# A change to a kernel

A Trainium2 kernel in raw Bass. Each change is traced through the code before it is run; then its result is given, and at the end why.

## The inputs

From the reference program:

~~~python
D_MODEL = 2048
BATCH = 1
SEQ = 256
DEPTH = 1
DEC_BATCH = 8
DEC_SEQ = 8
PAST_LEN = 256
PAGE_SIZE = 128
F32 = jnp.float32
N_META = 16
RMS_EPS = 1e-6
M_H = 4
M_DK = 128
M_DV = 256
M_CHUNK = 64
F_BIAS_INIT = 3.0
A_H = 8
A_DH = 128
IDX_H = 16
IDX_D = 64
TOPK_MAX = 256
Q_BLOCK = 128
REL_BUCKETS = 32
REL_MAX_DIST = 128
PEER_H = 8
PEER_DQ = 256
N_KEYS = 128
N_EXPERTS = N_KEYS * N_KEYS
PEER_TOPK = 16
PEER_BLOCK = 128
IN_SPLITS = (M_H * M_DK, M_H * M_DK, M_H * M_DV, M_H * M_DV, M_H, M_H,
             A_H * A_DH, A_H * A_DH, A_H * A_DH, IDX_H * IDX_D, IDX_D, IDX_H)
P_IN = sum(IN_SPLITS)
MIX = M_H * M_DV + A_H * A_DH
kernel_name = 'mlstm_dsa_peer_hybrid_step'
_drawn_inputs = setup_inputs
def setup_inputs(seed: int = 0) -> dict:
    key = jax.random.key(seed)
    ks = jax.random.split(key, 24)
    n_pages = PAST_LEN // PAGE_SIZE
    n_used = DEC_BATCH * n_pages
    n_pool = n_used + max(1, n_used // 4)
    def nrm(k, shape, s):
        return jax.random.normal(k, shape, F32) * s
    page_table = jax.random.permutation(ks[8], n_pool)[:n_used].reshape(DEC_BATCH, n_pages).astype(jnp.int32)
    return {
        'x_prompt': nrm(ks[0], (BATCH, SEQ, D_MODEL), 1.0),
        'x_sample': nrm(ks[1], (DEC_BATCH, DEC_SEQ, D_MODEL), 1.0),
        'cache_k': nrm(ks[2], (DEPTH, n_pool, PAGE_SIZE, A_H, A_DH), 1.0),
        'cache_v': nrm(ks[3], (DEPTH, n_pool, PAGE_SIZE, A_H, A_DH), 1.0),
        'cache_kidx': nrm(ks[4], (DEPTH, n_pool, PAGE_SIZE, IDX_D), 1.0),
        'state_C': nrm(ks[5], (DEPTH, DEC_BATCH, M_H, M_DK, M_DV), 0.1),
        'state_n': nrm(ks[6], (DEPTH, DEC_BATCH, M_H, M_DK), 0.1),
        'state_m': nrm(ks[7], (DEPTH, DEC_BATCH, M_H), 1.0),
        'page_table': page_table,
        'meta_tokens': nrm(ks[9], (N_META, D_MODEL), 1.0),
        'rel_bias': nrm(ks[10], (REL_BUCKETS, A_H), 0.5),
        'final_norm_g': 1.0 + nrm(ks[11], (D_MODEL,), 0.02),
        'norm1_g': 1.0 + nrm(ks[12], (DEPTH, D_MODEL), 0.02),
        'w_in': nrm(ks[13], (DEPTH, D_MODEL, P_IN), D_MODEL ** -0.5),
        'b_i': nrm(ks[14], (DEPTH, M_H), 0.1),
        'b_f': F_BIAS_INIT + nrm(ks[15], (DEPTH, M_H), 0.1),
        'mh_norm_g': 1.0 + nrm(ks[16], (DEPTH, M_H * M_DV), 0.02),
        'w_out': nrm(ks[17], (DEPTH, MIX, D_MODEL), MIX ** -0.5),
        'norm2_g': 1.0 + nrm(ks[18], (DEPTH, D_MODEL), 0.02),
        'peer_wq': nrm(ks[19], (DEPTH, D_MODEL, PEER_H * PEER_DQ), D_MODEL ** -0.5),
        'peer_k1': nrm(ks[20], (DEPTH, PEER_H, N_KEYS, PEER_DQ // 2), (PEER_DQ // 2) ** -0.5),
        'peer_k2': nrm(ks[21], (DEPTH, PEER_H, N_KEYS, PEER_DQ // 2), (PEER_DQ // 2) ** -0.5),
        'peer_u': nrm(ks[22], (DEPTH, N_EXPERTS, D_MODEL), D_MODEL ** -0.5),
        'peer_v': nrm(ks[23], (DEPTH, N_EXPERTS, D_MODEL), PEER_H ** -0.5),
    }
def setup_inputs(seed=0):
    import zlib
    import numpy as np
    out = dict(_drawn_inputs(seed))
    spreads = {}
    factors = {'final_norm_g': 8.423, 'b_f': 8.0, 'mh_norm_g': 3.107, 'norm2_g': 3.274}
    for name, (base, spread) in spreads.items():
        noise = np.random.default_rng([zlib.crc32(name.encode()), seed]).standard_normal(out[name].shape)
        drawn = base * np.exp(spread * noise) if base else spread * noise
        out[name] = __import__('jax').numpy.asarray(drawn.astype(out[name].dtype))
    for name, factor in factors.items():
        out[name] = (out[name] * factor).astype(out[name].dtype)
    return out
~~~

## The kernel

This version passes the check below. Parts that the changes do not touch are left out, as marked.

~~~python
from contextlib import ExitStack
import numpy as np
import concourse.bass as bass
from concourse import mybir
ALU = mybir.AluOpType
ACT = mybir.ActivationFunctionType
F32 = mybir.dt.float32
I32 = mybir.dt.int32
U32 = mybir.dt.uint32
FR = mybir.dt.float32r
AX_X = mybir.AxisListType.X
P = 128
D = 2048
KC = D // P
META, SEQ, SB, ST = 16, 256, 8, 8
TP = META + SEQ
TS = SB * ST
T = TP + TS
N = SEQ + TS
MH, DK, DV = 4, 128, 256
AH, DH = 8, 128
IH, ID = 16, 64
TOPK_P = 64
PAST, PAGE = 256, 128
TOPK_S = (PAST + ST) // 4
KS = PAST + ST
NK = 128
PH, PK = 8, 16
BUCKETS = 32
EPS = 1e-6
NEG = -1.0e30
GONE = -3.0e38
C_MQ, C_MK, C_MV, C_MO = 0, 512, 1024, 2048
C_IG, C_FG = 3072, 3076
C_AQ, C_AK, C_AV, C_IQ, C_IK, C_IW = 3080, 4104, 5128, 6152, 7176, 7240
J_MQ, J_MK, J_MV, J_MO, J_AQ, J_AK, J_AV, J_IQ = 0, 4, 8, 16, 24, 32, 40, 48
NJ = 56
NAT = [(0, 128), (128, 128), (256, 16), (TP, TS)]
XTILES = [(0, 128), (128, 128), (256, 80)]
NTILES = [(0, 128), (128, 128), (256, 64)]
BTW = 400
RW = 528
NU, NV, ND = 6, 6, 8
LAG = 20
HB = 16
LD = 256
SMALL_LOADS = 11
def bucket_of(rel):
    rel = np.maximum(rel, 0)
    half = BUCKETS // 2
    nf = np.maximum(rel, 1).astype(np.float32)
    scale = np.float32(np.log(128 / half))
    large = half + (np.log(nf / np.float32(half)).astype(np.float32) / scale * np.float32(BUCKETS - half)).astype(np.int32)
    return np.where(rel < half, rel, np.minimum(large, BUCKETS - 1))
def constants():
    p = np.arange(P)
    out = {}
    out["ident"] = np.eye(P)
    out["ones"] = np.ones((P, P))
    out["iota"] = np.tile(np.arange(P), (P, 1))
    s = np.arange(TP)
    out["causal_p"] = np.stack([np.where(s[None] <= META + 128 * i + p[:, None], 0, NEG) for i in range(2)], 1).reshape(P, -1)
    t = META + np.arange(SEQ)
    out["decay_p"] = np.stack([np.where(c + p[:, None] <= t[None], 0, NEG) for c, _ in NAT[:3]], 1).reshape(P, -1)
    r = np.arange(TS)
    same = r[:, None] // ST == r[None] // ST
    out["decay_s"] = np.where(same & (r[:, None] <= r[None]), 0, NEG)
    ks = np.arange(KS)
    out["causal_s"] = np.where(ks[None] <= PAST + (r % ST)[:, None], 0, NEG)
    out["head_row"] = (np.arange(MH)[:, None, None] == np.arange(MH)[None, :, None]).repeat(P, 2).reshape(MH, -1)
    out["spread_h"] = np.arange(IH)[:, None] == (p // ST)[None]
    out["same_t"] = (p % ST)[:, None] == np.tile(np.arange(ST), SB)[None]
    ht = np.arange(AH * ST)
    out["pick_b"] = ((r // ST)[:, None, None] == np.arange(SB)[None, :, None]) & ((r % ST)[:, None, None] == (ht % ST)[None, None])
    out["pick_b"] = out["pick_b"].reshape(TS, -1)
    out["flip"] = np.eye(P)[::-1]
    out["flip_t"] = np.kron(np.eye(AH), np.eye(ST)[::-1])
    out["bucket_hot"] = np.arange(BUCKETS)[:, None] == bucket_of(271 - np.arange(RW))[None]
    at, packed, col = {}, [], 0
    for name, a in out.items():
        at[name] = (col, a.shape)
        packed.append(np.pad(a.astype(np.float32), ((0, P - a.shape[0]), (0, 0))))
        col += a.shape[1]
    return at, np.concatenate(packed, 1)
def plan_jobs():
# ... lines 86 to 117 left out
    for i in range(3):
        jobs += [("x2n", i, q) for q in range(4)]
    return {k: n for n, k in enumerate(jobs)}
def build(nc, a, o, consts, const_at):
    JOB = plan_jobs()
    ctx = ExitStack()
    base = 16512
    def at(name, offset, shape, dt=F32):
        return nc.alloc_sbuf_tensor_at(name, shape, dt, offset=base + offset, align_bytes=4)
    def sem(name):
        return ctx.enter_context(nc.semaphore(name))
    U_DR, V_DR = a["peer_u"][0], a["peer_v"][0]
    ROUNDS = [PH * PK, PH * PK, PH * PK // 2]
    FIRST = [0, PH * PK, 2 * PH * PK]
    TOTAL = sum(ROUNDS)
    COLS = [P, P, TS]
    def tail_sync(sp, out, load_weights):
        for q in range(SB):
            evacuated(sp, ("sO", q))
        load_weights(2)
        for n, name in enumerate(("peer_k1", "peer_k2")):
            sp.dma_start(knat[n][:], a[name][0].rearrange("h k d -> k h d")).then_inc(S["knat_in"], 16)
        load_weights(3)
        sp.wait_ge(S["topk_read"], 1)
        g = a["final_norm_g"]
        sp.dma_start(gf[:], bass.AP(tensor=g.tensor, offset=g.offset, ap=[[0, P], [1, D]])).then_inc(S["gf_in"], 16)
        for t, (c, w) in enumerate(NTILES):
            sp.wait_ge(S["y_done"], t + 1)
            dst = o["y_prompt"][0][c:c + w] if t < 2 else o["y_sample"].rearrange("b t d -> (b t) d")
            out(dst, ynat[t][0:w, :])
    def tail_tensor(pe, open_bank, close, flip, norm_sum, weight_loop, loop_read):
# ... lines 149 to 174 left out
        for i in range(3):
            for q in range(4):
                b = open_bank(("x2n", i, q))
                for n in range(4):
                    mm = flip(b[:, n * P:(n + 1) * P], x2[:, 4 * q + n, P * i:P * i + P], P)
                close(mm)
        banks_idle(pe, ("x2n", 2, 3))
        for t, (c, w) in enumerate(NTILES):
            acc = bank[4 * (t % 2):4 * (t % 2) + 4]
            if t == 2:
                pe.wait_ge(S["y_done"], 1)
            for d in range(4):
                for n in range(4):
                    pe.matmul(acc[d][0:w, n * P:(n + 1) * P], h1T[:, 4 * d + n, c:c + w], ident[:], start=(n == 0), stop=False, skip_group_check=True)
            for j in range(ROUNDS[t]):
                r = FIRST[t] + j
                pe.wait_ge(S["diag_done"], r + 1)
                pe.wait_ge(v_in[r % NV], 16 * (r // NV + 1))
                for d in range(4):
                    mm = pe.matmul(acc[d][0:w, :], diag[r % ND][:, 0:w], vslot[r % NV][:, 512 * d:512 * d + 512],
                                   start=False, stop=(j == ROUNDS[t] - 1), skip_group_check=True)
                mm.then_inc(S["acc_done"], 1)
    def tail_scalar(act, link, square_all, root, loop_copy):
        for q in range(4):
            b = take(act, ("k12", q))
            give(nc.scalar.copy(kT12[:, 4 * q:4 * q + 4, :], b[:].rearrange("p (n w) -> p n w", n=4)), ("k12", q))
        act.wait_ge(S["proj_lo"], 2 + 2 * 18)
        act.wait_ge(S["proj_hi"], 2 + 2 * 18)
        square_all(1, h1T, squares2, lambda c: None)
        root(("norm2",), 1, N)
        for k in range(KC):
            act.wait_ge(S["x2_done"], k + 1)
            nc.scalar.copy(x2h[:, k, :], x2[:, k, 0:N]).then_inc(S["x2h_done"], 1)
        loop_copy(3, qqT[:, :, 0:N])
        for i in range(3):
            for q in range(4):
                b = take(act, ("pS", i, q))
                give(nc.scalar.copy(sc[i][:, 4 * q:4 * q + 4, :], b[:].rearrange("p (n w) -> p n w", n=4)), ("pS", i, q))
        for i in range(3):
            for q in range(4):
                b = take(act, ("x2n", i, q))
                give(nc.scalar.copy(x2n[i][:, 512 * q:512 * q + 512], b[:]), ("x2n", i, q))
        def gate_exp(i):
            act.wait_ge(S["best_done"], i + 1)
            nc.scalar.activation(gate[i][:], gate[i][:], ACT.Exp).then_inc(S["gate_exp"], 1)
        def row_scale(t):
            acc, w = bank[4 * (t % 2):4 * (t % 2) + 4], COLS[t]
            act.wait_ge(S["acc_done"], FIRST[t] + ROUNDS[t])
            for d in range(4):
                ins = nc.scalar.activation(ynat[t][0:w, 512 * d:512 * d + 512], acc[d][0:w, :], ACT.Square, accum_out=ssq[0:w, d:d + 1])
            ins.then_inc(S["sums_sq"], 1)
            act.wait_ge(S["sums_ms"], t + 1)
            nc.scalar.activation(ssq[0:w, 0:1], ssq[0:w, 0:1], ACT.Sqrt).then_inc(S["sums_rms"], 1)
        gate_exp(0)
        for t in range(3):
            for h in range(ROUNDS[t] // HB):
                batch = FIRST[t] // HB + h
                cols = slice(HB * h, HB * h + HB)
                act.wait_ge(S["dot_done"], HB * (batch + 1))
                nc.scalar.activation(dots[t % 2][:, cols], dots[t % 2][:, cols], ACT.Gelu).then_inc(S["gelu_done"], 1)
                if t == 0 and h in (1, 4):
                    gate_exp(1 if h == 1 else 2)
                if t and h == 1:
                    row_scale(t - 1)
                act.wait_ge(S["coef_done"], batch + 1)
                for j in range(HB * h, HB * h + HB):
                    r = FIRST[t] + j
                    if r >= ND:
                        act.wait_ge(S["acc_done"], r - ND + 1)
                    src = ident if t < 2 else ident2[:]
                    nc.scalar.activation(diag[r % ND][:, 0:COLS[t]], src, ACT.Copy, scale=coef[t % 2][:, j:j + 1]).then_inc(S["diag_done"], 1)
        row_scale(2)
    def tail_pool(pool):
        evacuated(pool, ("x2n", 2, 3))
        for r in range(TOTAL + LAG):
            if r < TOTAL:
                t = 0 if r < FIRST[1] else 1 if r < FIRST[2] else 2
                if r == FIRST[t]:
                    pool.wait_ge(S["e_done"], t + 1)
                rows_ = expert2 if t == 2 else expert[t]
                if r >= NU:
                    pool.wait_ge(S["dot_done"], r - NU + 1)
                nc.gpsimd.indirect_dma_start(out=uslot[r % NU][:], out_offset=None, in_=U_DR,
                                             in_offset=bass.IndirectOffsetOnAxis(ap=rows_[:, r - FIRST[t]:r - FIRST[t] + 1], axis=0)).then_inc(u_in[r % NU], 16)
            if r >= LAG:
                v = r - LAG
                t = 0 if v < FIRST[1] else 1 if v < FIRST[2] else 2
                rows_ = expert2 if t == 2 else expert[t]
                if v >= NV:
                    pool.wait_ge(S["acc_done"], v - NV + 1)
                nc.gpsimd.indirect_dma_start(out=vslot[v % NV][:], out_offset=None, in_=V_DR,
                                             in_offset=bass.IndirectOffsetOnAxis(ap=rows_[:, v - FIRST[t]:v - FIRST[t] + 1], axis=0)).then_inc(v_in[v % NV], 16)
    def tail_vector(dve, link, mean, loop_copy):
        for q in range(SB):
            evacuated(dve, ("sO", q))
        with dve.Fori(0, 4) as i:
            for c in range(4):
                dve.wait_ge(S["proj_mm"], i * 4 + (14 * 4 + 5 + c))
                dst = xT[:, bass.ds(i * 4 + c, 1), META:T]
                nc.vector.tensor_tensor(dst, dst, bank[c][:, 0:N].rearrange("p (a n) -> p a n", a=1), ALU.add)\
                    .then_inc(S["proj_lo" if c < 2 else "proj_hi"], 1)
        dve.wait_ge(S["proj_lo"], 2 + 2 * 18)
        dve.wait_ge(S["proj_hi"], 2 + 2 * 18)
# ... lines 278 to 292 left out
        def candidates(i, k):
            if k % 4 == 0:
                evacuated(dve, ("pS", i, k // 4))
            for r in range(2):
                top = best[:, k, 8 * r:8 * r + 8]
                link(nc.vector.max(top, sc[i][:, k, :]))
                link(nc.vector.max_index(besti[:, k, 8 * r:8 * r + 8], top, sc[i][:, k, :]))
                if r == 0:
                    link(nc.vector.match_replace(sc[i][:, k, :], top, sc[i][:, k, :], GONE))
        def pair_sums(i):
            evacuated(dve, ("pS", 2, 3))
            cview = cand[:].rearrange("p h (k j) -> p h k j", k=PK)
            link(nc.vector.tensor_tensor(cview, rows4(side(best, 0)), cols4(side(best, 1)), ALU.add))
            link(nc.vector.tensor_copy(bestf[:], besti[:]))
        def best_pairs(i, h):
            for r in range(2):
                top = sums[:, h, 8 * r:8 * r + 8]
                link(nc.vector.max(top, cand[:, h, :]))
                link(nc.vector.max_index(pair[:, h, 8 * r:8 * r + 8], top, cand[:, h, :]))
                if r == 0:
                    link(nc.vector.match_replace(cand[:, h, :], top, cand[:, h, :], GONE))
        def places(i):
            nc.vector.tensor_tensor(gate[i][:], sums[:], sums[:, :, 0:1].to_broadcast([P, PH, PK]), ALU.subtract).then_inc(S["best_done"], 1)
            link(nc.vector.tensor_scalar(place[:, 0], pair[:], 4, None, ALU.logical_shift_right))
            link(nc.vector.tensor_scalar(place[:, 1], pair[:], 15, None, ALU.bitwise_and))
            link(nc.vector.tensor_copy(placef[:], place[:]))
        def key_of(n):
            link(nc.vector.tensor_tensor(equal[:], rows4(placef[:, n]), cols4(iota[:, 0:PK].rearrange("p (h k) -> p h k", h=1).to_broadcast([P, PH, PK])), ALU.is_equal))
            link(nc.vector.tensor_tensor(equal[:], equal[:], cols4(side(bestf, n)), ALU.mult))
            link(nc.vector.tensor_reduce(slot[:, n, :].rearrange("p (h k) -> p h k", h=PH), equal[:], AX_X, ALU.add))
        def gates_and_rows(i):
            link(nc.vector.scalar_tensor_tensor(expert[i][:], slot_of[i][:, 0, :], float(NK), slot_of[i][:, 1, :], ALU.mult, ALU.add))
            dve.wait_ge(S["gate_exp"], i + 1)
            link(nc.vector.tensor_reduce(gsum[:, 0:PH], gate[i][:], AX_X, ALU.add))
            link(nc.vector.reciprocal(gsum[:, PH:2 * PH], gsum[:, 0:PH]))
            ins = nc.vector.tensor_tensor(gate[i][:], gate[i][:], gsum[:, PH:2 * PH].rearrange("p (h a) -> p h a", a=1).to_broadcast([P, PH, PK]), ALU.mult)
            if i == 2:
                link(ins)
                flat = gate[2][:].rearrange("p h k -> p (h k)")
                for n in range(2):
                    half = slice(TS * n, TS * n + TS)
                    nc.vector.tensor_copy(expert2[half, :], expert[2][half, half])
                    ins = nc.vector.tensor_copy(gate2[half, :], flat[half, half])
            ins.then_inc(S["e_done"], 1)
        def topk_step(i, u):
            if u < 2 * PH:
                candidates(i, u)
            elif u == 2 * PH:
                pair_sums(i)
            elif u <= 3 * PH:
                best_pairs(i, u - 2 * PH - 1)
            elif u == 3 * PH + 1:
                places(i)
            elif u <= 3 * PH + 3:
                key_of(u - 3 * PH - 2)
        STEPS = 3 * PH + 4
        slot_of = [slot, slot, slot]
        for u in range(STEPS):
            topk_step(0, u)
        gates_and_rows(0)
        link(nc.vector.tensor_tensor(ident2[:], ident[:, 0:TS], ident[:, TS:P], ALU.add))
        def coefficients(batch):
            t = 0 if batch < FIRST[1] // HB else 1 if batch < FIRST[2] // HB else 2
            h = batch - FIRST[t] // HB
            cols = slice(HB * h, HB * h + HB)
            weight = gate[t][:].rearrange("p h k -> p (h k)") if t < 2 else gate2[:]
            dve.wait_ge(S["gelu_done"], batch + 1)
            nc.vector.tensor_tensor(coef[t % 2][:, cols], dots[t % 2][:, cols], weight[:, cols], ALU.mult).then_inc(S["coef_done"], 1)
        def row_out(t):
            acc, w = bank[4 * (t % 2):4 * (t % 2) + 4], COLS[t]
            dve.wait_ge(S["sums_sq"], t + 1)
            link(nc.vector.tensor_reduce(gsum[0:w, 0:1], ssq[0:w, 0:4], AX_X, ALU.add))
            nc.vector.tensor_scalar(ssq[0:w, 0:1], gsum[0:w, 0:1], 1.0 / D, EPS, ALU.mult, ALU.add).then_inc(S["sums_ms"], 1)
            dve.wait_ge(S["sums_rms"], t + 1)
            link(nc.vector.reciprocal(gsum[0:w, 1:2], ssq[0:w, 0:1]))
            if t == 0:
                dve.wait_ge(S["gf_in"], 16)
            for d in range(4):
                part = slice(512 * d, 512 * d + 512)
                ins = nc.vector.scalar_tensor_tensor(ynat[t][0:w, part], acc[d][0:w, :], gsum[0:w, 1:2], gf[0:w, part], ALU.mult, ALU.mult)
            ins.then_inc(S["y_done"], 1)
        for t in range(3):
            evacuated(dve, ("x2n", t, 3))
            for j in range(ROUNDS[t]):
                r = FIRST[t] + j
                dve.wait_ge(u_in[r % NU], 16 * (r // NU + 1))
                nc.vector.tensor_tensor_reduce(uslot[r % NU][:], uslot[r % NU][:], x2n[t][:], 1.0, 0.0, ALU.mult, ALU.add,
                                               dots[t % 2][:, j:j + 1]).then_inc(S["dot_done"], 1)
                if r >= HB and r % HB == 3:
                    coefficients(r // HB - 1)
                if t and j == 2 * HB + 6:
                    row_out(t - 1)
                if t == 0:
                    if 2 <= j < 2 + STEPS:
                        topk_step(1, j - 2)
                    if j == 2 + STEPS + HB:
                        gates_and_rows(1)
                    if 50 <= j < 50 + STEPS:
                        topk_step(2, j - 50)
                    if j == 50 + STEPS + HB:
                        gates_and_rows(2)
                        dve.sem_inc(S["topk_read"], 1)
        coefficients(TOTAL // HB - 1)
        row_out(2)
    with ctx:
        NC0 = 3 * P
        c0 = at("c0", 0, [P, NC0])
        ident, ones, iota = c0[:, 0:P], c0[:, P:2 * P], c0[:, 2 * P:3 * P]
        gcol = at("gcol", 1536, [P, 56])
        rnorm = at("rnorm", 5888, [P, T])
        small = 7232
        xT = at("xT", 8192, [P, KC, T])
        h1T = xT[:, :, META:T]
        PR = 29696
        CH = T * 4
        projT = at("projT", PR, [P, NJ, T])
        xnat = at("xnat", PR, [P, 3, D])
        WR = PR + NJ * CH
# ... lines 411 to 413 left out
        NR = WR + 33024 + KC * CH
# ... lines 415 to 428 left out
        CS = NR + 41024
        c1 = at("c1", CS, [P, const_at["bucket_hot"][0] - NC0])
        def const(name):
            c, shape = const_at[name]
            return c1[0:shape[0], c - NC0:c - NC0 + shape[1]]
# ... lines 434 to 462 left out
        ML = PR + J_MV * CH
# ... lines 464 to 468 left out
        AV = PR + J_AV * CH
        qz = at("qz", AV, [P, SB * (TS + ST)])
        kwz = at("kwz", AV + 2304, [TS, SB, DK])
        MX = WR + 33024
# ... lines 473 to 485 left out
        SI = PR + 16384
# ... lines 487 to 496 left out
        SW = NR + 16448
# ... lines 498 to 504 left out
        X2 = 29696
        x2h = at("x2h", X2, [P, KC, N], FR)
        x2l = at("x2l", X2 + 20480, [P, KC, N], FR)
        x2 = at("x2", X2 + 40960, [P, KC, 3 * P])
        squares2 = [at(f"squares2_{n}", X2 + 65536 + 1280 * n, [P, N]) for n in range(2)]
        qqT = at("qqT", WR + 33024, [P, KC, 3 * P])
        knat = [at(f"knat{n}", 162560 + 8192 * n, [P, PH, P]) for n in range(2)]
        kT12 = at("kT12", 178944, [P, 2 * PH, P])
        x2n = [at(f"x2n{n}", o_, [P, D]) for n, o_ in enumerate((162560, 170752, 187136))]
        sc = [at(f"sc{n}", o_, [P, 2 * PH, NK]) for n, o_ in enumerate((98304, 195328, 203520))]
        TK = 132096
        best = at("best", TK, [P, 2 * PH, PK])
        besti = at("besti", TK + 1024, [P, 2 * PH, PK], U32)
        bestf = at("bestf", TK + 2048, [P, 2 * PH, PK])
        pair = at("pair", TK + 3072, [P, PH, PK], U32)
        sums = at("sums", TK + 3584, [P, PH, PK])
        gsum = at("gsum", TK + 4096, [P, 2 * PH])
        slot = at("slot", TK + 4160, [P, 2, PH * PK])
        QD = WR + 33024
        cand = at("cand", QD, [P, PH, PK * PK])
        equal = at("equal", QD + 8192, [P, PH, PK, PK])
        place = at("place", QD + 16384, [P, 2, PH, PK], U32)
        placef = at("placef", QD + 17408, [P, 2, PH, PK])
        expert = [at(f"expert{n}", 2048 + 512 * n, [P, PH * PK], I32) for n in range(3)]
        gate = [at(f"gate{n}", 3584 + 512 * n, [P, PH, PK]) for n in range(3)]
        dots = [at(f"dots{n}", 5120 + 512 * n, [P, PH * PK]) for n in range(2)]
        coef = [at(f"coef{n}", 6144 + 512 * n, [P, PH * PK]) for n in range(2)]
        expert2 = at("expert2", small, [P, PH * PK // 2], I32)
        gate2 = at("gate2", small + 256, [P, PH * PK // 2])
        ssq = at("ssq", small + 512, [P, 4])
        ident2 = at("ident2", 137600, [P, 64])
        uslot = [at(f"uslot{n}", X2 + 8192 * n, [P, D]) for n in range(NU)]
        vslot = [at(f"vslot{n}", X2 + 8192 * (NU + n), [P, D]) for n in range(NV)]
        diag = [at(f"diag{n}", X2 + 8192 * (NU + NV) + 512 * n, [P, P]) for n in range(ND)]
        gf = at("gf", QD, [P, D])
        ynat = [at(f"ynat{n}", o_, [P, D]) for n, o_ in enumerate((195328, 203520, 178944))]
        bank = [ctx.enter_context(nc.psum_tensor(f"bank{i}", [P, 512], F32)) for i in range(8)]
        rb_dram = nc.dram_tensor("rb_dram", (AH, RW), F32).ap()
        bank_free = [sem(f"bank_free{i}") for i in range(8)]
        mm_ready = sem("mm_ready")
        S = {n: sem(n) for n in (
            "const_in", "ki_sent", "v_sent", "m_sent", "nsa_done", "attn_done", "small_in", "x_in",
            "gatew_in", "bhot_in", "bt_in", "act_step", "vec_step", "square", "square_used",
            "rnorm_sqrt", "rnorm_done", "xn_done", "xnh_done", "xnl_done", "w_hi", "w_lo", "w_in0", "w_in1",
            "proj_mm", "proj_lo", "proj_hi", "gates", "gates_ln", "rows_done", "rows_exp", "ones_set",
            "decay_done", "kw_done", "hn", "ssq", "rms", "cout_sent", "c_in0", "c_in1", "c_sent0", "c_sent1",
            "qz_zero", "kwz_done", "natk_sent0", "natk_sent1", "out_sent", "row_sent", "relu_used", "logit_done",
            "exp_done", "prob_done", "iqz_zero", "iqz_done", "kin_in0", "kin_in1", "wz_done", "keepS_done",
            "qpad_zero", "qpad_done", "k_in0", "k_in1", "v_in0", "v_in1", "logitS_done", "expS_done", "probS_done",
            "x2_done", "x2h_done", "x2l_done", "qq_dup", "knat_in", "cand_done", "best_done", "gate_exp", "e_done",
            "dot_done", "gelu_done", "coef_done", "diag_done", "acc_done", "sums_sq", "sums_ms", "sums_rms", "y_done", "gf_in", "topk_read",
        )}
        u_in = [sem(f"u_in{n}") for n in range(NU)]
        v_in = [sem(f"v_in_{n}") for n in range(NV)]
        def take(eng, key):
            eng.wait_ge(mm_ready, JOB[key] + 1)
            return bank[JOB[key] % 8]
        def give(ins, key):
            return ins.then_inc(bank_free[JOB[key] % 8], 1)
        def evacuated(eng, key):
            eng.wait_ge(bank_free[JOB[key] % 8], JOB[key] // 8 + 1)
        def banks_idle(eng, key, which=range(8)):
            for b in which:
                n = (JOB[key] - b) // 8 + 1
                if n > 0:
                    eng.wait_ge(bank_free[b], n)
# ... lines 571 to 580 left out
        def _(sp):
            def out(dst, src):
                outs_sent[0] += 1
                sp.dma_start(dst, src).then_inc(S["out_sent"], 16)
            def load_weights(n):
                w, col, iters = w_parts[n]
                with sp.Fori(0, iters) as i:
                    for s in range(2):
                        sp.wait_ge(S["proj_mm"], (i + w_first[n]) * 4 + 2 * (s + 1))
                        src = w.rearrange("(k p) n -> p k n", p=P)[:, :, bass.ds(i * (2 * LD) + (col + LD * s), LD)]
                        sp.dma_start(wring[s][:], src).then_inc(S[f"w_in{s}"], 16)
            sp.dma_start(c0[:], consts[:, 0:NC0]).then_inc(S["const_in"], 16)
            xp, xs, mt = a["x_prompt"][0], a["x_sample"].rearrange("b t d -> (b t) d"), a["meta_tokens"]
# ... lines 594 to 600 left out
            sp.dma_start(grow[48:56, :], a["mh_norm_g"][0].rearrange("(k p) -> k p", p=P)).then_inc(S["small_in"], 16)
            sp.dma_start(c1[:], consts[:, NC0:NC0 + c1.shape[1]]).then_inc(S["small_in"], 16)
            sp.dma_start(bi[:], a["b_i"].rearrange("a h -> h a")).then_inc(S["small_in"], 16)
            sp.dma_start(bf[:], a["b_f"].rearrange("a h -> h a")).then_inc(S["small_in"], 16)
# ... lines 605 to 616 left out
            sp.dma_start(bhot[:], consts[0:BUCKETS, cb:cb + RW]).then_inc(S["bhot_in"], 16)
            def rows_out(name, i, c=None):
                c0_, w_ = NAT[i]
                if i < 3:
                    dst = o[f"{name}_prompt"][0, 0]
                    dst = dst.rearrange("t h d -> t (h d)") if name != "kidx" else dst
                    dst = dst[c0_:c0_ + w_]
                else:
                    dst = o[f"{name}_sample"][0].rearrange("b t h d -> (b t) (h d)") if name != "kidx" \
                        else o[f"{name}_sample"][0].rearrange("b t d -> (b t) d")
                if c is not None:
                    dst = dst[:, c:c + 512]
                return dst
# ... lines 630 to 644 left out
            def load_C(h):
                s = h % 2
                sp.dma_start(C0[s][:, :, 0:DV], a["state_C"][0][:, h].rearrange("b k v -> k b v")).then_inc(S[f"c_in{s}"], 16)
# ... lines 648 to 670 left out
            src = bass.AP(tensor=rb_dram.tensor, offset=rb_dram.offset, ap=[[1, P], [RW, AH], [1, BTW]])
            sp.dma_start(bt_raw[:], src).then_inc(S["bt_in"], 16)
            for h in range(AH):
                src = bass.AP(tensor=rb_dram.tensor, offset=rb_dram.offset + RW * h + 8, ap=[[1, ST], [1, KS]])
                sp.dma_start(bs_raw[ST * h:ST * h + ST], src).then_inc(S["bt_in"], 16)
            page = [sp.value_load(pages[0:1, n:n + 1], min_val=0, max_val=a["cache_k"].shape[1] - 1) for n in range(2 * SB)]
            for b in range(SB):
# ... lines 678 to 685 left out
            for b in range(SB):
# ... lines 687 to 690 left out
                for g in range(2):
                    sp.dma_start(kpage[s][:, g, :], a["cache_k"][0, page[2 * b + g]].rearrange("t h d -> t (h d)")).then_inc(S[f"k_in{s}"], 16)
                    sp.dma_start(vpage[s][:, g, :], a["cache_v"][0, page[2 * b + g]].rearrange("t h d -> t (h d)")).then_inc(S[f"v_in{s}"], 16)
                sp.dma_start(vnew[s][:], av_nat[ST * b:ST * b + ST, 3, :]).then_inc(S[f"v_in{s}"], 16)
            tail_sync(sp, out, load_weights)
            sp.wait_ge(S["out_sent"], 16 * outs_sent[0])
        @block.tensor
        def _(pe):
            def open_bank(key):
                if JOB[key] >= 8:
                    pe.wait_ge(bank_free[JOB[key] % 8], JOB[key] // 8)
                return bank[JOB[key] % 8]
            def close(mm):
                mm.then_inc(mm_ready, 1)
            def flip(out_, in_, rows):
                return pe.transpose(out_, in_, ident[0:rows, 0:rows])
            def norm_sum(key, turn, width, squares_):
                b = open_bank(key)
                for c in range(KC):
                    pe.wait_ge(S["square"], KC * turn + c + 1)
                    mm = pe.matmul(b[:, 0:width], ones, squares_[c % 2][:, 0:width], start=(c == 0), stop=(c == KC - 1))
                    if c < KC - 1:
                        mm.then_inc(S["square_used"], 1)
                close(mm)
            def weight_loop(n, rhs):
                first, iters, width = w_first[n], w_parts[n][2], N if n > 1 else T
                with pe.Fori(0, iters) as i:
                    for s in range(2):
                        if n == 2:
                            pe.wait_ge(S[f"w_in{s}"], (i + (first + 1)) * 16)
                        for c in range(2):
                            dst_ = bank[2 * s + c][:, 0:width]
                            if n != 2:
                                pe.wait_ge(S["w_lo"], i * 4 + (split_from[n] + 2 * s + c + 1))
                            pe.wait_ge(S["proj_lo" if s == 0 else "proj_hi"], (i + first) * 2 + (c + 1))
                            for k in range(KC):
                                if n == 2:
# ... lines 728 to 733 left out
            def loop_read(n):
                done = 2 + 2 * (w_first[n] + w_parts[n][2])
                pe.wait_ge(S["proj_lo"], done)
                pe.wait_ge(S["proj_hi"], done)
# ... lines 738 to 901 left out
            for q in range(SB):
# ... lines 903 to 929 left out
                evacuated(pe, ("sP", q))
                pe.wait_ge(S[f"v_in{q % 2}"], 48 * (q // 2 + 1))
                for h in range(AH):
                    cols = slice(ST * h, ST * h + ST)
# ... lines 934 to 939 left out
        def _(act):
            steps = [0]
            def link(ins):
                steps[0] += 1
                ins.then_inc(S["act_step"], 1)
                act.wait_ge(S["act_step"], steps[0])
            def square_all(turn, src, squares_, ready):
                for c in range(KC):
                    ready(c)
                    if c >= 2:
                        act.wait_ge(S["square_used"], (KC - 1) * turn + c - 1)
                    nc.scalar.activation(squares_[c % 2][:, 0:src.shape[2]], src[:, c, :], ACT.Square).then_inc(S["square"], 1)
            def root(key, turn, width):
                evacuated(act, key)
                nc.scalar.activation(rnorm[:, 0:width], rnorm[:, 0:width], ACT.Sqrt).then_inc(S["rnorm_sqrt"], 1)
            def loop_copy(n, dst):
                first, iters, width = w_first[n], w_parts[n][2], dst.shape[2]
                def high(i, c):
                    if c % 2 == 0:
                        act.wait_ge(S[f"w_in{c // 2}"], (i + (first + 1)) * 16)
                    act.wait_ge(S["proj_mm"], (i + first) * 4 + (c + 3))
                    nc.scalar.copy(wh[n][c % 2][:], wring[c // 2][:, :, P * (c % 2):P * (c % 2) + P]).then_inc(S["w_hi"], 1)
# ... lines 962 to 974 left out
            def x_ready(c):
                if c % 4 == 0:
                    for i in range(3):
                        evacuated(act, ("x", i, c // 4))
# ... lines 979 to 1063 left out
        @block.gpsimd
        def _(pool):
            evacuated(pool, ("iw",))
            evacuated(pool, ("gcols",))
            nc.gpsimd.memset(mv_nat[:, :, :, DV:DV + 1], 1.0).then_inc(S["ones_set"], 1)
            evacuated(pool, ("nat", 3, 3))
            nc.gpsimd.memset(qz[:], 0.0).then_inc(S["qz_zero"], 1)
            evacuated(pool, ("nout",))
            nc.gpsimd.memset(iqz[:], 0.0)
            nc.gpsimd.memset(wz[:], 0.0).then_inc(S["iqz_zero"], 1)
            pool.wait_ge(S["iqz_done"], 1)
            pool.wait_ge(S["attn_done"], 1)
            nc.gpsimd.memset(qpad[:], 0.0).then_inc(S["qpad_zero"], 1)
            tail_pool(pool)
        @block.vector
        def _(dve):
            steps = [0]
            def link(ins):
                steps[0] += 1
                ins.then_inc(S["vec_step"], 1)
                dve.wait_ge(S["vec_step"], steps[0])
            def mean(key, turn, width):
                b = take(dve, key)
                give(nc.vector.tensor_scalar(rnorm[:, 0:width], b[:, 0:width], 1.0 / D, EPS, ALU.mult, ALU.add), key)
                dve.wait_ge(S["rnorm_sqrt"], turn + 1)
                nc.vector.reciprocal(rnorm[:, 0:width], rnorm[:, 0:width]).then_inc(S["rnorm_done"], 1)
                dve.wait_ge(S["rnorm_done"], turn + 1)
            def loop_copy(n, dst):
                first, iters, width = w_first[n], w_parts[n][2], dst.shape[2]
                def low(i, c):
                    dve.wait_ge(S["w_hi"], i * 4 + (split_from[n] + c + 1))
                    part = slice(P * (c % 2), P * (c % 2) + P)
                    nc.vector.tensor_tensor(wl[c // 2][:, :, part], wring[c // 2][:, :, part], wh[n][c % 2][:].bitcast(F32), ALU.subtract)\
                        .then_inc(S["w_lo"], 1)
                def copy_last(i, c):
                    dve.wait_ge(S["proj_mm"], (i + (first - 1)) * 4 + (5 + c))
                    nc.vector.tensor_copy(dst[:, bass.ds(i * 4 + (c - 4), 1), :], bank[c][:, 0:width].rearrange("p (a t) -> p a t", a=1))\
                        .then_inc(S["proj_hi"], 1)
# ... lines 1102 to 1147 left out
            nc.vector.tensor_tensor(wrow[:, TP:T].rearrange("h (b t) -> h b t", t=ST), rrow[:, TP:T].rearrange("h (b t) -> h b t", t=ST),
                                    m0[:].rearrange("h (b a) -> h b a", a=1).to_broadcast([MH, SB, ST]), ALU.add).then_inc(S["rows_done"], 1)
            dve.wait_ge(S["ones_set"], 1)
            for i, (_, w) in enumerate(NAT):
# ... lines 1152 to 1167 left out
            for n in range(2):
                b = take(dve, ("bias", n))
                give(nc.vector.tensor_copy(brow[:, n * (RW // 2):(n + 1) * (RW // 2)], b[0:AH, 0:RW // 2]), ("bias", n))
            def head_output(b, rows_, i, e, turn, key, ht):
                s0, s1, s2 = (st[0:rows_, n + i:n + i + 1] for n in (0, 2, 4))
                link(nc.vector.tensor_scalar(s1, b[0:rows_, DV:DV + 1], -1.0, None, ALU.mult))
# ... lines 1174 to 1178 left out
                link(nc.vector.tensor_tensor_reduce(cout[0:rows_, :], ht[0:rows_, :], ht[0:rows_, :], 1.0, 0.0, ALU.mult, ALU.add, s2))
                nc.vector.tensor_scalar(s2, s2, 1.0 / DV, EPS, ALU.mult, ALU.add).then_inc(S["ssq"], 1)
                dve.wait_ge(S["rms"], turn)
                link(nc.vector.reciprocal(s0, s2))
                nc.vector.tensor_scalar(ht[0:rows_, :], ht[0:rows_, :], s0, None, ALU.mult).then_inc(S["hn"], 1)
            def mix_in(b, h, width, col, key):
                for c in range(2):
                    ins = nc.vector.scalar_tensor_tensor(mixT[:, 2 * h + c, col:col + width], b[:, c * width:(c + 1) * width], gcol[:, 48 + 2 * h + c:49 + 2 * h + c],
                                                         projT[:, J_MO + 2 * h + c, META + col:META + col + width], ALU.mult, ALU.mult)
                give(ins, key)
# ... lines 1189 to 1260 left out
            for i in range(2):
# ... lines 1262 to 1277 left out
                for h in range(AH + 1):
# ... lines 1279 to 1287 left out
                    if h:
                        k = i * AH + h - 1
                        dve.wait_ge(S["exp_done"], k + 1)
                        link(nc.vector.reciprocal(st[:, 4 + k % 2:5 + k % 2], st[:, 2 + k % 2:3 + k % 2]))
                        nc.vector.tensor_scalar(logit[k % 2][:], logit[k % 2][:], st[:, 4 + k % 2:5 + k % 2], None, ALU.mult).then_inc(S["prob_done"], 1)
            dve.wait_ge(S["iqz_zero"], 1)
            for e in range(2):
# ... lines 1295 to 1317 left out
            link(nc.vector.tensor_scalar(keepS[:], scoreS[:], -2.0e38, NEG, ALU.is_gt, ALU.mult))
            nc.vector.tensor_tensor(keepS[:], keepS[:], const("causal_s"), ALU.add).then_inc(S["keepS_done"], 1)
            dve.wait_ge(S["qpad_zero"], 1)
            for h in range(AH):
                ins = nc.vector.tensor_copy(qpad[:, :, (TS + ST) * h:(TS + ST) * h + ST], projT[:, J_AQ + h, TP:T].rearrange("p (b t) -> p b t", t=ST))
            ins.then_inc(S["qpad_done"], 1)
            for q in range(SB + 1):
                if q < SB:
                    if q >= 2:
                        take(dve, ("sP", q - 2))
                    b = take(dve, ("sL", q))
                    give(nc.vector.scalar_tensor_tensor(logitS[q % 2][:], b[0:AH * ST, 0:KS], scale_a, biasS[:], ALU.mult, ALU.add), ("sL", q))
                    evacuated(dve, ("sL", q))
                    nc.vector.tensor_reduce(stS[:, q % 2:q % 2 + 1], logitS[q % 2][:], AX_X, ALU.max, negate=True).then_inc(S["logitS_done"], 1)
                    dve.wait_ge(S["expS_done"], q + 1)
                    link(nc.vector.reciprocal(top8S[:, 0:1], stS[:, 2 + q % 2:3 + q % 2]))
                    nc.vector.tensor_scalar(logitS[q % 2][:], logitS[q % 2][:], top8S[:, 0:1], None, ALU.mult).then_inc(S["probS_done"], 1)
            tail_vector(dve, link, mean, loop_copy)
INS = ["x_prompt", "x_sample", "cache_k", "cache_v", "cache_kidx", "state_C", "state_n", "state_m", "page_table",
       "meta_tokens", "rel_bias", "final_norm_g", "norm1_g", "w_in", "b_i", "b_f", "mh_norm_g", "w_out", "norm2_g",
       "peer_wq", "peer_k1", "peer_k2", "peer_u", "peer_v"]
OUTS = [("y_prompt", (1, SEQ, D)), ("y_sample", (SB, ST, D)),
        ("k_prompt", (1, 1, TP, AH, DH)), ("v_prompt", (1, 1, TP, AH, DH)), ("kidx_prompt", (1, 1, TP, ID)),
        ("C_prompt", (1, 1, MH, DK, DV)), ("n_prompt", (1, 1, MH, DK)), ("m_prompt", (1, 1, MH)),
        ("k_sample", (1, SB, ST, AH, DH)), ("v_sample", (1, SB, ST, AH, DH)), ("kidx_sample", (1, SB, ST, ID)),
        ("C_sample", (1, SB, MH, DK, DV)), ("n_sample", (1, SB, MH, DK)), ("m_sample", (1, SB, MH))]
def kernel(**inputs):
    import concourse.bacc as bacc
    from concourse.bass_utils import run_bass_kernel_spmd
    nc = bacc.Bacc("TRN2", target_bir_lowering=False, num_devices=1)
    arrays, a, o = {}, {}, {}
    for name in INS:
        arrays[f"in_{name}"] = np.ascontiguousarray(inputs[name])
        dt = mybir.dt.from_np(arrays[f"in_{name}"].dtype)
        a[name] = nc.dram_tensor(f"in_{name}", arrays[f"in_{name}"].shape, dt, kind="ExternalInput").ap()
    for name, shape in OUTS:
        o[name] = nc.dram_tensor(f"out_{name}", shape, F32, kind="ExternalOutput").ap()
    const_at, packed = constants()
    arrays["in_constants"] = packed
    consts = nc.dram_tensor("in_constants", packed.shape, F32, kind="ExternalInput").ap()
    build(nc, a, o, consts, const_at)
    r = run_bass_kernel_spmd(nc, [arrays], core_ids=[0])
    return tuple(r.results[0][f"out_{name}"] for name, _ in OUTS)
~~~

## The check

Each version is built for the chip and then run in the instruction-level simulator with its race detector on. The run must end, and the outputs must be finite and agree with the reference within bounds. A version can fail by a data race, a semaphore race, a deadlock, NaN or inf, wrong values, a read of memory that it has not written, or a refusal by the build. The simulator fills memory that was never written with NaN and refuses most reads of bytes that still belong to an earlier tile.

## Change 1, to the kernel above

~~~diff
--- before.py
+++ after.py
@@ -40,9 +40,7 @@
 NTILES = [(0, 128), (128, 128), (256, 64)]
 BTW = 400
 RW = 528
-NU, NV, ND = 6, 6, 8
-LAG = 20
-HB = 16
+NG, ND = 6, 8
 LD = 256
 SMALL_LOADS = 11
 def bucket_of(rel):
@@ -126,7 +124,7 @@
         return nc.alloc_sbuf_tensor_at(name, shape, dt, offset=base + offset, align_bytes=4)
     def sem(name):
         return ctx.enter_context(nc.semaphore(name))
-    U_DR, V_DR = a["peer_u"][0], a["peer_v"][0]
+    UV_DR = a["peer_uv"]
     ROUNDS = [PH * PK, PH * PK, PH * PK // 2]
     FIRST = [0, PH * PK, 2 * PH * PK]
     TOTAL = sum(ROUNDS)
@@ -189,9 +187,9 @@
             for j in range(ROUNDS[t]):
                 r = FIRST[t] + j
                 pe.wait_ge(S["diag_done"], r + 1)
-                pe.wait_ge(v_in[r % NV], 16 * (r // NV + 1))
+                pe.wait_ge(row_in[r % NG], 16 * (r // NG + 1))
                 for d in range(4):
-                    mm = pe.matmul(acc[d][0:w, :], diag[r % ND][:, 0:w], vslot[r % NV][:, 512 * d:512 * d + 512],
+                    mm = pe.matmul(acc[d][0:w, :], diag[r % ND][:, 0:w], rows_in[r % NG][:, D + 512 * d:D + 512 * d + 512],
                                    start=False, stop=(j == ROUNDS[t] - 1), skip_group_check=True)
                 mm.then_inc(S["acc_done"], 1)
     def tail_scalar(act, link, square_all, root, loop_copy):
@@ -217,53 +215,41 @@
         def gate_exp(i):
             act.wait_ge(S["best_done"], i + 1)
             nc.scalar.activation(gate[i][:], gate[i][:], ACT.Exp).then_inc(S["gate_exp"], 1)
-        def row_scale(t):
+        def row_squares(t):
             acc, w = bank[4 * (t % 2):4 * (t % 2) + 4], COLS[t]
             act.wait_ge(S["acc_done"], FIRST[t] + ROUNDS[t])
             for d in range(4):
                 ins = nc.scalar.activation(ynat[t][0:w, 512 * d:512 * d + 512], acc[d][0:w, :], ACT.Square, accum_out=ssq[0:w, d:d + 1])
             ins.then_inc(S["sums_sq"], 1)
+        def row_root(t):
+            w = COLS[t]
             act.wait_ge(S["sums_ms"], t + 1)
             nc.scalar.activation(ssq[0:w, 0:1], ssq[0:w, 0:1], ACT.Sqrt).then_inc(S["sums_rms"], 1)
         gate_exp(0)
         for t in range(3):
-            for h in range(ROUNDS[t] // HB):
-                batch = FIRST[t] // HB + h
-                cols = slice(HB * h, HB * h + HB)
-                act.wait_ge(S["dot_done"], HB * (batch + 1))
-                nc.scalar.activation(dots[t % 2][:, cols], dots[t % 2][:, cols], ACT.Gelu).then_inc(S["gelu_done"], 1)
-                if t == 0 and h in (1, 4):
-                    gate_exp(1 if h == 1 else 2)
-                if t and h == 1:
-                    row_scale(t - 1)
-                act.wait_ge(S["coef_done"], batch + 1)
-                for j in range(HB * h, HB * h + HB):
-                    r = FIRST[t] + j
-                    if r >= ND:
-                        act.wait_ge(S["acc_done"], r - ND + 1)
-                    src = ident if t < 2 else ident2[:]
-                    nc.scalar.activation(diag[r % ND][:, 0:COLS[t]], src, ACT.Copy, scale=coef[t % 2][:, j:j + 1]).then_inc(S["diag_done"], 1)
-        row_scale(2)
+            for j in range(ROUNDS[t]):
+                r = FIRST[t] + j
+                act.wait_ge(S["dot_done"], r + 1)
+                nc.scalar.activation(dots[t % 2][:, j:j + 1], dots[t % 2][:, j:j + 1], ACT.Gelu).then_inc(S["gelu_done"], 1)
+                if t == 0 and j in (31, 80):
+                    gate_exp(1 if j == 31 else 2)
+                if t and j == 4:
+                    row_squares(t - 1)
+                if t and j == 8:
+                    row_root(t - 1)
+        row_squares(2)
+        row_root(2)
     def tail_pool(pool):
         evacuated(pool, ("x2n", 2, 3))
-        for r in range(TOTAL + LAG):
-            if r < TOTAL:
-                t = 0 if r < FIRST[1] else 1 if r < FIRST[2] else 2
-                if r == FIRST[t]:
-                    pool.wait_ge(S["e_done"], t + 1)
-                rows_ = expert2 if t == 2 else expert[t]
-                if r >= NU:
-                    pool.wait_ge(S["dot_done"], r - NU + 1)
-                nc.gpsimd.indirect_dma_start(out=uslot[r % NU][:], out_offset=None, in_=U_DR,
-                                             in_offset=bass.IndirectOffsetOnAxis(ap=rows_[:, r - FIRST[t]:r - FIRST[t] + 1], axis=0)).then_inc(u_in[r % NU], 16)
-            if r >= LAG:
-                v = r - LAG
-                t = 0 if v < FIRST[1] else 1 if v < FIRST[2] else 2
-                rows_ = expert2 if t == 2 else expert[t]
-                if v >= NV:
-                    pool.wait_ge(S["acc_done"], v - NV + 1)
-                nc.gpsimd.indirect_dma_start(out=vslot[v % NV][:], out_offset=None, in_=V_DR,
-                                             in_offset=bass.IndirectOffsetOnAxis(ap=rows_[:, v - FIRST[t]:v - FIRST[t] + 1], axis=0)).then_inc(v_in[v % NV], 16)
+        for t in range(3):
+            pool.wait_ge(S["e_done"], t + 1)
+            ids = expert2 if t == 2 else expert[t]
+            for j in range(ROUNDS[t]):
+                r = FIRST[t] + j
+                if r >= NG:
+                    pool.wait_ge(S["acc_done"], r - NG + 1)
+                nc.gpsimd.indirect_dma_start(out=rows_in[r % NG][:], out_offset=None, in_=UV_DR,
+                                             in_offset=bass.IndirectOffsetOnAxis(ap=ids[:, j:j + 1], axis=0)).then_inc(row_in[r % NG], 16)
     def tail_vector(dve, link, mean, loop_copy):
         for q in range(SB):
             evacuated(dve, ("sO", q))
@@ -351,18 +337,21 @@
             topk_step(0, u)
         gates_and_rows(0)
         link(nc.vector.tensor_tensor(ident2[:], ident[:, 0:TS], ident[:, TS:P], ALU.add))
-        def coefficients(batch):
-            t = 0 if batch < FIRST[1] // HB else 1 if batch < FIRST[2] // HB else 2
-            h = batch - FIRST[t] // HB
-            cols = slice(HB * h, HB * h + HB)
+        def diagonal(t, j):
+            r = FIRST[t] + j
             weight = gate[t][:].rearrange("p h k -> p (h k)") if t < 2 else gate2[:]
-            dve.wait_ge(S["gelu_done"], batch + 1)
-            nc.vector.tensor_tensor(coef[t % 2][:, cols], dots[t % 2][:, cols], weight[:, cols], ALU.mult).then_inc(S["coef_done"], 1)
-        def row_out(t):
-            acc, w = bank[4 * (t % 2):4 * (t % 2) + 4], COLS[t]
+            src = ident if t < 2 else ident2[:]
+            dve.wait_ge(S["gelu_done"], r + 1)
+            if r >= ND:
+                dve.wait_ge(S["acc_done"], r - ND + 1)
+            nc.vector.tensor_scalar(diag[r % ND][:, 0:COLS[t]], src, dots[t % 2][:, j:j + 1], weight[:, j:j + 1], ALU.mult, ALU.mult).then_inc(S["diag_done"], 1)
+        def row_mean(t):
+            w = COLS[t]
             dve.wait_ge(S["sums_sq"], t + 1)
             link(nc.vector.tensor_reduce(gsum[0:w, 0:1], ssq[0:w, 0:4], AX_X, ALU.add))
             nc.vector.tensor_scalar(ssq[0:w, 0:1], gsum[0:w, 0:1], 1.0 / D, EPS, ALU.mult, ALU.add).then_inc(S["sums_ms"], 1)
+        def row_out(t):
+            acc, w = bank[4 * (t % 2):4 * (t % 2) + 4], COLS[t]
             dve.wait_ge(S["sums_rms"], t + 1)
             link(nc.vector.reciprocal(gsum[0:w, 1:2], ssq[0:w, 0:1]))
             if t == 0:
@@ -375,24 +364,29 @@
             evacuated(dve, ("x2n", t, 3))
             for j in range(ROUNDS[t]):
                 r = FIRST[t] + j
-                dve.wait_ge(u_in[r % NU], 16 * (r // NU + 1))
-                nc.vector.tensor_tensor_reduce(uslot[r % NU][:], uslot[r % NU][:], x2n[t][:], 1.0, 0.0, ALU.mult, ALU.add,
-                                               dots[t % 2][:, j:j + 1]).then_inc(S["dot_done"], 1)
-                if r >= HB and r % HB == 3:
-                    coefficients(r // HB - 1)
-                if t and j == 2 * HB + 6:
+                dve.wait_ge(row_in[r % NG], 16 * (r // NG + 1))
+                u = rows_in[r % NG][:, 0:D]
+                nc.vector.tensor_tensor_reduce(u, u, x2n[t][:], 1.0, 0.0, ALU.mult, ALU.add, dots[t % 2][:, j:j + 1]).then_inc(S["dot_done"], 1)
+                if j:
+                    diagonal(t, j - 1)
+                elif t:
+                    diagonal(t - 1, ROUNDS[t - 1] - 1)
+                if t and j == 6:
+                    row_mean(t - 1)
+                if t and j == 10:
                     row_out(t - 1)
                 if t == 0:
                     if 2 <= j < 2 + STEPS:
                         topk_step(1, j - 2)
-                    if j == 2 + STEPS + HB:
+                    if j == 2 + STEPS + 8:
                         gates_and_rows(1)
                     if 50 <= j < 50 + STEPS:
                         topk_step(2, j - 50)
-                    if j == 50 + STEPS + HB:
+                    if j == 50 + STEPS + 8:
                         gates_and_rows(2)
                         dve.sem_inc(S["topk_read"], 1)
-        coefficients(TOTAL // HB - 1)
+        diagonal(2, ROUNDS[2] - 1)
+        row_mean(2)
         row_out(2)
     with ctx:
         NC0 = 3 * P
@@ -528,14 +522,12 @@
         expert = [at(f"expert{n}", 2048 + 512 * n, [P, PH * PK], I32) for n in range(3)]
         gate = [at(f"gate{n}", 3584 + 512 * n, [P, PH, PK]) for n in range(3)]
         dots = [at(f"dots{n}", 5120 + 512 * n, [P, PH * PK]) for n in range(2)]
-        coef = [at(f"coef{n}", 6144 + 512 * n, [P, PH * PK]) for n in range(2)]
         expert2 = at("expert2", small, [P, PH * PK // 2], I32)
         gate2 = at("gate2", small + 256, [P, PH * PK // 2])
         ssq = at("ssq", small + 512, [P, 4])
         ident2 = at("ident2", 137600, [P, 64])
-        uslot = [at(f"uslot{n}", X2 + 8192 * n, [P, D]) for n in range(NU)]
-        vslot = [at(f"vslot{n}", X2 + 8192 * (NU + n), [P, D]) for n in range(NV)]
-        diag = [at(f"diag{n}", X2 + 8192 * (NU + NV) + 512 * n, [P, P]) for n in range(ND)]
+        rows_in = [at(f"rows_in{n}", X2 + 16384 * n, [P, 2 * D]) for n in range(NG)]
+        diag = [at(f"diag{n}", X2 + 16384 * NG + 512 * n, [P, P]) for n in range(ND)]
         gf = at("gf", QD, [P, D])
         ynat = [at(f"ynat{n}", o_, [P, D]) for n, o_ in enumerate((195328, 203520, 178944))]
         bank = [ctx.enter_context(nc.psum_tensor(f"bank{i}", [P, 512], F32)) for i in range(8)]
@@ -552,10 +544,9 @@
             "exp_done", "prob_done", "iqz_zero", "iqz_done", "kin_in0", "kin_in1", "wz_done", "keepS_done",
             "qpad_zero", "qpad_done", "k_in0", "k_in1", "v_in0", "v_in1", "logitS_done", "expS_done", "probS_done",
             "x2_done", "x2h_done", "x2l_done", "qq_dup", "knat_in", "cand_done", "best_done", "gate_exp", "e_done",
-            "dot_done", "gelu_done", "coef_done", "diag_done", "acc_done", "sums_sq", "sums_ms", "sums_rms", "y_done", "gf_in", "topk_read",
+            "dot_done", "gelu_done", "diag_done", "acc_done", "sums_sq", "sums_ms", "sums_rms", "y_done", "gf_in", "topk_read",
         )}
-        u_in = [sem(f"u_in{n}") for n in range(NU)]
-        v_in = [sem(f"v_in_{n}") for n in range(NV)]
+        row_in = [sem(f"row_in{n}") for n in range(NG)]
         def take(eng, key):
             eng.wait_ge(mm_ready, JOB[key] + 1)
             return bank[JOB[key] % 8]
@@ -1348,10 +1339,14 @@
     arrays, a, o = {}, {}, {}
     for name in INS:
         arrays[f"in_{name}"] = np.ascontiguousarray(inputs[name])
+        if name in ("peer_u", "peer_v"):
+            continue
         dt = mybir.dt.from_np(arrays[f"in_{name}"].dtype)
         a[name] = nc.dram_tensor(f"in_{name}", arrays[f"in_{name}"].shape, dt, kind="ExternalInput").ap()
     for name, shape in OUTS:
         o[name] = nc.dram_tensor(f"out_{name}", shape, F32, kind="ExternalOutput").ap()
+    arrays["in_peer_uv"] = np.concatenate([arrays.pop("in_peer_u")[0], arrays.pop("in_peer_v")[0]], 1)
+    a["peer_uv"] = nc.dram_tensor("in_peer_uv", arrays["in_peer_uv"].shape, F32, kind="ExternalInput").ap()
     const_at, packed = constants()
     arrays["in_constants"] = packed
     consts = nc.dram_tensor("in_constants", packed.shape, F32, kind="ExternalInput").ap()
~~~

### Trace

**Step 1, the hunks.**
- Constants: `NU, NV, LAG, HB` go; `NG, ND = 6, 8`.
- `U_DR, V_DR` become `UV_DR = a["peer_uv"]`.
- PE: waits on `row_in[r % NG]`; moving operand is `rows_in[..][:, D + 512 * d:...]`.
- ACT: `row_scale` splits into `row_squares` (j 4) and `row_root` (j 8). Gelu runs per column, and the diag writes leave ACT.
- Pool: one gather per round into `rows_in`, gated by `acc_done`.
- DVE: `diagonal` replaces `coefficients`; `row_mean` at j 6, `row_out` at j 10; `gates_and_rows` at j 38 and 86.
- Memory: `coef`, `uslot`, `vslot` go; `rows_in` is 6 x 16384 B; `diag` moves to `X2 + 16384 * NG`.
- Semaphores: `coef_done`, `u_in`, `v_in` go; `row_in` arrives.
- Host: `peer_u` and `peer_v` are concatenated along axis 1.

**Step 2, addresses.** X2 = 29696. Slots start at 29696, 46080, 62464, 78848, 95232, 111616 and end at 128000. `diag` takes 8 x 512 B, 128000 to 132096, which equals TK. The old sum was 12 x 8192 = 98304, the same total, so nothing moves. `slot` ends at 132096 + 4160 + 1024 = 137280, `ident2` is 137600 to 137856, and QD is 104960 + 33024 = 137984. No new overlap.

**Step 3, can the earlier first write of the upper slots hit live data?** Old V gathers came after r = 20; now slots 3 to 5 are written by the first six gathers. Bytes there: `x2` (70656 to 95232), `squares2`, `sc[0]` (98304 to 106496), and the weight buffers from 104960. Pool first executes `evacuated(pool, ("x2n", 2, 3))`, hence the PE reads of `x2` are complete. It then executes `pool.wait_ge(S["e_done"], t + 1)`. `e_done` 1 comes from `gates_and_rows(0)`, behind all DVE reads of `sc[0]`; those follow the pS banks, which follow the PE's projection matmuls. Weight-ring readers on ACT and DVE feed those same matmuls. The loop details are partly left out, but the printed chain through `loop_copy` and `pS` covers them. DVE's first `diag` write at j 1 is behind `pS` evacuation too.

**Step 4, slot reuse.** Gather r = 6 waits `acc_done >= 1`. `acc_done` 1 needs `diag_done >= 1`, which is `diagonal(0, 0)`, which needs `gelu_done >= 1`, which needs `dot_done >= 1`. So both the PE read of the right half and the DVE in-place write of the left half of slot 0 are finished. Middle: r = 130, slot 4, waits `acc_done >= 125`, which is round 124, also slot 4. Last: r = 319, slot 1, waits 314, round 313, slot 1. The value check: r = 319 waits for 16 x 54 = 864; slot 1 gets rounds 1, 7, ..., 319, which is 54. Both DVE and PE have passed the earlier value before the next increment is issued, since round r - 6 was consumed by both. No wait can be met by two gathers.

**Step 5, is the per-round cycle a deadlock?** DVE issues `diagonal(t, j - 1)` after dot j, so dot 1 must not depend on acc 0. Row 1's gather needs no acc until r = 6, and r = 6 needs acc 0, which needs only dot 1 to have been issued. In general dot r + 1 needs acc r - 5, already reachable. `diagonal` for r = 8 waits `acc_done >= 1`, met by round 0. At a tile edge, r = 127 is issued at t = 1, j = 0 by the `elif t` branch with `COLS[0]` and `gate[0]`; its row 128 needs `e_done >= 2`, set at j 38 and long past. The final `diagonal(2, 63)` follows the loop. Total diag increments: 127 + 1 + 127 + 1 + 63 + 1 = 320.

**Step 6, gate ordering against ACT.** STEPS = 28. `places(1)` is u = 25, j = 27; ACT waits `best_done >= 2` at j 31, after dot 31, so no cycle. DVE asks for `gate_exp >= 2` at j 38, where dots to 38 are issued and ACT needs only 32. `places(2)` is j = 75; ACT waits at j 80; DVE asks at j 86. `slot` for i = 1 is read at 38, before topk 2 begins at 50, and topk 2 ends at j 77, before 86. `topk_read` still follows `gates_and_rows(2)`, so `gf` over `cand` stays behind it.

**Step 7, row normalisation.** At t = 1 ACT reaches j 4 and waits `acc_done >= 128`. Round 127 needs `diagonal(0, 127)`, issued by DVE at j 0, with `gelu_done >= 128` already given. DVE at j 6 first runs `diagonal(1, 5)`, which needs gelu 5, which is after `row_squares(0)`: consistent. `row_mean` gives `sums_ms`, ACT takes it at j 8 (needs dot 8, issued later by DVE with nothing blocking), and DVE takes `sums_rms` at j 10. `diagonal(1, 9)` before it needs gelu 9, behind `row_root`. No cycle. At the end the order is `diagonal`, `row_mean(2)`, `row_out(2)` against `row_squares(2)`, `row_root(2)`: it matches.

**Step 8, PSUM.** Tile 0 uses banks 0 to 3, tile 1 banks 4 to 7. ACT reads 0 to 3 after `acc_done` 128 while PE writes 4 to 7. DVE reads them only after `sums_rms`, past ACT's reads. PE returns to 0 to 3 at t = 2 with `pe.wait_ge(S["y_done"], 1)`. For tile 1's output, ACT and DVE read 4 to 7 while PE writes 0 to 3. The Trainium skill's bank x quadrant rule is kept.

**Step 9, the new DVE operands.** `tensor_scalar` takes `src` and two [P, 1] pointers, both fp32; the Trainium skill's VectorE page requires two [P, 1] scalars to share a dtype, which holds. All start at partition 0. Does DVE read fresh data? The dots column is ACT's, waited by `gelu_done`. `gate[t]` was last written on DVE with `e_done`; Pool waited for that before the gather whose `row_in` DVE has waited for, and the skill warns that same-engine order alone is no fence, so this semaphore chain is what closes it. `ident2` is written under `link`. A `diag` slot is rewritten after acc r - 8.

**Step 10, dots reuse.** At t = 2, column j of `dots[0]` is rewritten; ACT's gelu and DVE's diagonal for tile 0 were both consumed by acc rounds below 128. At t = 1, j = 0 the dot goes to `dots[1]` while `diagonal(0, 127)` reads `dots[0]`. ACT's column j and DVE's column j + 1 are distinct bytes.

**Step 11, values and the gather.** ident x gelu(dot) x gate equals the former ident x coef. The combined table is [16384, 4096] fp32; row e holds u then v, matching `0:D` and `D + 512 * d`. Output [P, 4096] is 16 KiB, the slot width. The highest row offset is 16383 x 16384 B, under 2^28. The loop's `continue` keeps both arrays for the later `pop`, and the printed code has no other user of `peer_u`. No printed line still names HB, NU, NV or LAG; the left-out lines cannot be checked.

**Step 12, forecast.** No fault was found. The riskiest new access is the immediate gather into slots 3 to 5 over `sc[0]` and the weight buffers, closed by `pool.wait_ge(S["e_done"], t + 1)`. Next is the `gate[t]` read in `diagonal`, closed through `e_done` and `row_in`. The version is expected to pass.

Verdict before the run: it passes the check (chance of passing: 90 in 100).

### Result

The version passed the check. It also gave the right result on a Trainium2 chip.

## Why change 1 passed

A near version deadlocked:

~~~text
DeadlockException: Deadlock detected!
simulate(): machine quiescent with 17 timeline(s) still parked — deadlock:
  core 0 I-11310: parked on SemWait { wait: SyncWait { sync_type: semaphore, id: 186, ant_name: Some("gelu_done"), wait_mode: sem_ge_imm, wait_value: Some(134), wait_reg: None }, receive_overhead_ns: 11 }
  core 0 I-4370: parked on SemWait { wait: SyncWait { sync_type: semaphore, id: 187, ant_name: Some("diag_done"), wait_mode: sem_ge_imm, wait_value: Some(134), wait_reg: None }, receive_overhead_ns: 12 }
[cut]
~~~

From that version to this one (the hunks that bear on the fault; one other is left out):

~~~diff
--- before.py
+++ after.py
@@ -216,5 +216,5 @@
             act.wait_ge(S["best_done"], i + 1)
             nc.scalar.activation(gate[i][:], gate[i][:], ACT.Exp).then_inc(S["gate_exp"], 1)
-        def row_scale(t):
+        def row_squares(t):
             acc, w = bank[4 * (t % 2):4 * (t % 2) + 4], COLS[t]
             act.wait_ge(S["acc_done"], FIRST[t] + ROUNDS[t])
@@ -222,4 +222,6 @@
                 ins = nc.scalar.activation(ynat[t][0:w, 512 * d:512 * d + 512], acc[d][0:w, :], ACT.Square, accum_out=ssq[0:w, d:d + 1])
             ins.then_inc(S["sums_sq"], 1)
+        def row_root(t):
+            w = COLS[t]
             act.wait_ge(S["sums_ms"], t + 1)
             nc.scalar.activation(ssq[0:w, 0:1], ssq[0:w, 0:1], ACT.Sqrt).then_inc(S["sums_rms"], 1)
@@ -233,6 +235,9 @@
                     gate_exp(1 if j == 31 else 2)
                 if t and j == 4:
-                    row_scale(t - 1)
-        row_scale(2)
+                    row_squares(t - 1)
+                if t and j == 8:
+                    row_root(t - 1)
+        row_squares(2)
+        row_root(2)
     def tail_pool(pool):
         evacuated(pool, ("x2n", 2, 3))
@@ -341,9 +346,11 @@
                 dve.wait_ge(S["acc_done"], r - ND + 1)
             nc.vector.tensor_scalar(diag[r % ND][:, 0:COLS[t]], src, dots[t % 2][:, j:j + 1], weight[:, j:j + 1], ALU.mult, ALU.mult).then_inc(S["diag_done"], 1)
-        def row_out(t):
-            acc, w = bank[4 * (t % 2):4 * (t % 2) + 4], COLS[t]
+        def row_mean(t):
+            w = COLS[t]
             dve.wait_ge(S["sums_sq"], t + 1)
             link(nc.vector.tensor_reduce(gsum[0:w, 0:1], ssq[0:w, 0:4], AX_X, ALU.add))
             nc.vector.tensor_scalar(ssq[0:w, 0:1], gsum[0:w, 0:1], 1.0 / D, EPS, ALU.mult, ALU.add).then_inc(S["sums_ms"], 1)
+        def row_out(t):
+            acc, w = bank[4 * (t % 2):4 * (t % 2) + 4], COLS[t]
             dve.wait_ge(S["sums_rms"], t + 1)
             link(nc.vector.reciprocal(gsum[0:w, 1:2], ssq[0:w, 0:1]))
@@ -365,5 +372,7 @@
                 elif t:
                     diagonal(t - 1, ROUNDS[t - 1] - 1)
-                if t and j == 7:
+                if t and j == 6:
+                    row_mean(t - 1)
+                if t and j == 10:
                     row_out(t - 1)
                 if t == 0:
~~~

The easiest break is the normalisation handshake inside the per-round pipeline at t = 1. DVE's `diagonal(1, j - 1)` waits for ACT's gelu of the previous column, so ACT must not stop for a DVE result that lies behind a later `diagonal`.

In the near version ACT, at j = 4, had given `gelu_done` 133. `row_scale(0)` then waited for `sums_ms` 1. The matching `row_out(0)` stood at j = 7. DVE first needed `diagonal(1, 5)` at j = 6, with r = 133, which waits for `gelu_done` 134. That is the first printed park; the second, `diag_done` 134, is PE at round 133. ACT's own park is cut from the message, so its place is read from the code.

Here `row_squares(0)` at j = 4 waits only for `acc_done` 128. Its last diagonal was issued at j = 0. ACT goes on and gives 134 to 137. DVE passes `diagonal(1, 5)` and runs `row_mean(0)` at j = 6. `row_root(0)` waits after gelu 137. DVE reaches `row_mean` needing only gelu 134, so `sums_ms` always arrives. `diagonal(1, 9)` at j = 10 needs 138, behind `row_root`, whose input is already on its way. The deciding rule is from the code: each engine runs its stream in order, so no wait may close a cycle.

The trace in hindsight. The forecast was right. Step 7 decided it: it placed `row_squares`, `row_mean`, `row_root` and `row_out` against the gelu each neighbouring `diagonal` needs, and found no cycle. That is exactly where the near version stopped. Steps 5 and 6 closed the slot-reuse and gate cycles. Step 7's "nothing blocking" for dot 8 is short but holds: row 136's gather needs `acc_done` 131, which needs gelu 131. Step 3 leans partly on `loop_copy` and other left-out lines, and step 11 leaves the unseen lines open for old names; the pass and the right chip result settle both doubts.

To carry over. When a batched handshake between two engines becomes per-item, list each side's waits in issue order around every extra exchange. Check that the item before the reply does not need work queued behind the request, splitting the exchange if it does.
